# A change to a kernel

A Trainium2 kernel in Tile. Each change is traced through the code before it is run; then its result is given, and at the end why.

## The inputs

From the reference program:

~~~python
D_MODEL = 1024
BATCH = 1
SEQ = 512
DEPTH = 2
GRID_W = 64
CTX_LEN = 256
N_MIXERS = 3
HEAD_DIM = 64
ROPE_BASE = 10000.0
ROPE_PAIRS_PER_AXIS = HEAD_DIM // 4
Q_BLOCK = 128
NORM_EPS = 1e-6
NEG_INF = -1e30
DIFF_HEADS = D_MODEL // (2 * HEAD_DIM)
NA_HEADS = D_MODEL // HEAD_DIM
NA_KH_MAX = 8
NA_KW = 16
SWA_HEADS = D_MODEL // HEAD_DIM
SWA_KV_HEADS = SWA_HEADS // 4
SWA_WINDOW = 128
D_FF = 2816
CONV_W = 3
N_LAYERS_A = (DEPTH + N_MIXERS - 1) // N_MIXERS
N_LAYERS_B = (DEPTH + N_MIXERS - 2) // N_MIXERS
N_LAYERS_C = (DEPTH + N_MIXERS - 3) // N_MIXERS
DEPTH_2 = 1
CHUNK = 64
F_TINY = 1e-30
DN_HEADS = 4
DN_DK = 128
DN_DV = 128
DN_QK = DN_HEADS * DN_DK
DN_V = DN_HEADS * DN_DV
CONV_K = 3
HG_HEADS = 4
HG_DK = 128
HG_DV = 128
HG_K = HG_HEADS * HG_DK
HG_V = HG_HEADS * HG_DV
N_GROUPS = 4
EXPERTS_PER_GROUP = 8
N_EXPERTS = N_GROUPS * EXPERTS_PER_GROUP
TOP_K_IN_GROUP = 2
D_EXPERT = D_MODEL // 2
MOE_BLOCK = 128
N_IN = sum(IN_SIZES)
F32 = jnp.float32
def setup_inputs(seed=0):
    out = dict(first_inputs(seed))
    for name, value in second_inputs(seed + 1).items():
        if name != "x":
            out[name + "_2"] = value
    return out
def setup_inputs(seed=0):
    import zlib
    import numpy as np
    out = dict(_drawn_inputs(seed))
    spreads = {}
    factors = {'ffn_conv_b': 2.927,
     'ctx_2': 6.583,
     'c_ctx_2': 8.0,
     'b_ada_2': 2.958,
     'g_mix_2': 7.435,
     'g_ffn_2': 4.584,
     'g_final_2': 7.38,
     'dn_norm_g_2': 8.0,
     'hg_norm_g_2': 8.0,
     'b_router_grp_2': 37.717,
     'b_router_exp_2': 43.872}
    for name, (base, spread) in spreads.items():
        noise = np.random.default_rng([zlib.crc32(name.encode()), seed]).standard_normal(out[name].shape)
        drawn = base * np.exp(spread * noise) if base else spread * noise
        out[name] = jnp.asarray(drawn.astype(out[name].dtype))
    for name, factor in factors.items():
        out[name] = (out[name] * factor).astype(out[name].dtype)
    return out
~~~

## The kernel

This version passes the check below. Parts that the changes do not touch are left out, as marked.

~~~python
import math
from contextlib import ExitStack
import numpy as np
import concourse.bass as bass
import concourse.tile as tile
from concourse import mybir
F32 = mybir.dt.float32
FR = mybir.dt.float32r
I32 = mybir.dt.int32
OP = mybir.AluOpType
AF = mybir.ActivationFunctionType
AX = mybir.AxisListType
PSUM = bass.MemoryType.PSUM
P = 128
D = 1024
S = 512
C = 256
T = S + C
KD = D // P
DFF = 2816
NPAIR = DFF // P
EPS = 1e-6
LAM_INIT = 0.8 - 0.6 * math.exp(0.0)
class Pack:
    def __init__(self):
        self.off, self.parts, self.n = {}, [], 0
    def add(self, name, a):
        a = np.asarray(a)
        assert a.shape[0] == P and a.ndim == 2, (name, a.shape)
        self.off[name] = (self.n, a.shape[1])
        self.parts.append(a)
        self.n += a.shape[1]
def cols(v):
    v = np.asarray(v).reshape(-1)
    return v.reshape(-1, P).T
def kchunks(w, groups):
    k = w.shape[0] // P
    out = []
    for g in groups:
        sub = w[:, g] if not isinstance(g, slice) else w[:, g]
        out.append(sub.reshape(k, P, -1).transpose(1, 0, 2).reshape(P, -1))
    return np.stack(out)
def vchunks(w, c0):
    out = [rchunks(w[:, c0 + p * 256:c0 + (p + 1) * 256], 4, 256) for p in range(4)]
    return np.concatenate(out)
def rchunks(w, rows, ncol):
    k, n = w.shape[0] // P, w.shape[1]
    out = []
    for r in range(0, k, rows):
        for c in range(0, n, ncol):
            sub = w[r * P:(r + rows) * P, c:c + ncol]
            out.append(sub.reshape(rows, P, ncol).transpose(1, 0, 2).reshape(P, -1))
    return np.stack(out)
def rope_const():
    t = np.arange(S)
    row = (t // 64).astype(np.float32)
    col = (t % 64).astype(np.float32)
    inv = (np.float32(10000.0) ** (-np.arange(16, dtype=np.float32) / np.float32(16))).astype(np.float32)
    cs = np.zeros((P, 2, S), np.float32)
    for p in range(P):
        d = p % 64
        ang = (row if d < 32 else col) * inv[d % 16]
        cs[p, 0] = np.cos(ang)
        cs[p, 1] = np.sin(ang) * (-1.0 if d % 32 < 16 else 1.0)
    return cs.reshape(P, 2 * S)
# ... lines 66 to 72 left out
        st = np.clip(c - 8, 0, 48)
# ... lines 74 to 78 left out
    return np.concatenate(out, axis=2)
# ... lines 80 to 132 left out
NHD = 4
W_QKV, W_BA, W_HQ, W_HF, W_HI, W_Z, W_HZ, W_G = 0, 12, 13, 17, 25, 29, 33, 37
def win_chunks(w):
    sl = lambda c: w[:, c:c + P]
    g = [sl(j * 512 + h * P) for h in range(4) for j in range(3)]
    ba = np.zeros((w.shape[0], P), w.dtype)
    ba[:, :16] = w[:, 2048:2064]
    g.append(ba)
    for base, n in ((2064, 4), (2576, 8), (3600, 4), (1536, 4), (4112, 4), (4624, 16)):
        g += [sl(base + j * P) for j in range(n)]
    return np.concatenate([kchunks(x, [slice(0, P)]) for x in g])
def rows(v):
    return np.repeat(np.asarray(v).reshape(1, -1), P, axis=0)
# ... lines 146 to 169 left out
        lo = (r[:, None] // (2 * s) == r[None, :] // (2 * s)) & (r[:, None] // s > r[None, :] // s)
# ... lines 171 to 181 left out
NE = 32
BIG = 1 << 20
# ... lines 184 to 198 left out
PW = 0.8
def run(g):
    for _ in g:
        pass
# ... lines 203 to 229 left out
def fin(g):
    while True:
        try:
            next(g)
        except StopIteration as e:
            return e.value
def chain(*gs):
    for g in gs:
        yield from g
class Kern:
    def __init__(self, ctx, tc, I, off):
        self.ctx, self.tc, self.nc, self.I, self.off = ctx, tc, tc.nc, I, off
# ... lines 242 to 244 left out
        self.const = ctx.enter_context(tc.tile_pool(name="const", bufs=1))
        self.sm = ctx.enter_context(tc.tile_pool(name="sm", bufs=4))
        self.dram = ctx.enter_context(tc.tile_pool(name="dram", bufs=1, space=bass.MemoryType.DRAM))
# ... lines 248 to 254 left out
        self.ident = self.tl(self.const, [P, P], F32, "ident")
# ... lines 256 to 260 left out
    def tl(self, pool, shape, dt, tag, bufs=None):
        self.uid += 1
        return pool.tile(shape, dt, name=f"{tag}_{self.uid}", tag=tag, bufs=bufs)
    SETS = {AF.Exp: "natural_log_exp_and_others", AF.Ln: "natural_log_exp_and_others",
            AF.Silu: "silu_and_others", AF.Sigmoid: "sigmoid_and_others"}
    def act(self, out, in_, func, **kw):
        nc = self.nc
        want = self.SETS.get(func)
        if want is not None and want != self.cur_set:
            pre = nc.scalar.preload_act_table_set(want).ins
            for n in self.set_users:
                self.nosync(pre, n)
            self.cur_set, self.set_ins, self.set_users = want, pre.name, []
        r = nc.scalar.activation(out, in_, func, **kw)
        if want is not None:
            self.nosync(r.ins, self.set_ins)
            self.set_users.append(r.ins.name)
        return r
    def nosync(self, ins, name):
        self.tc.add_manual_dep(ins, name, mybir.DependencyInfo(
            mybir.DependencyClass.NoSync, mybir.DependencyReason.DATA), reason="order")
    def psum(self, nmm):
        self.pst.close()
        self.nmm = nmm
        self.ps = self.pools(self.pst, f"ps{nmm}", space=PSUM)
    def mm(self):
        return self.tl(self.ps, [P, 512], F32, "mm", self.nmm)
    def big(self):
        return self.tl(self.ps, [P, 1024], F32, "big", 2)
    def v(self, name, j=0, n=None):
        o, w = self.off[name]
        return self.vecs[:, o + j:o + j + (w - j if n is None else n)]
    def pools(self, stack, name, **kw):
        return stack.enter_context(self.tc.tile_pool(name=name, bufs=1, reuse_waits="tile", **kw))
    def load_raw(self, src):
        raw = self.tl(self.wp, [P, 1024], F32, "wraw", 2)[:, :src.shape[-1]]
        self.nc.sync.dma_start(out=raw, in_=src)
        return raw
    def load_w(self, src):
        raw = self.load_raw(src)
        n = src.shape[-1]
        hi = self.tl(self.wp, [P, 1024], FR, "whi", 3)[:, :n]
        lo = self.tl(self.wp, [P, 1024], FR, "wlo", 3)[:, :n]
        self.nc.scalar.activation(hi, raw, AF.Copy)
        self.nc.gpsimd.tensor_tensor(lo, raw, hi.bitcast(F32), op=OP.subtract)
        return hi, lo
    def mm3(self, w, kc, outs, first=True, last=True):
        for _ in self.g_mm3(w, kc, outs, first, last):
            pass
    def g_mm3(self, w, kc, outs, first=True, last=True):
        nc = self.nc
        whi, wlo = w
        nk = len(outs[0][1])
        for k in range(nk):
            sl = kc(k)
            for ps, xs in outs:
                nc.tensor.matmul(ps, whi[:, sl], xs[k][0], start=(first and k == 0), stop=False)
                nc.tensor.matmul(ps, whi[:, sl], xs[k][1], start=False, stop=False)
            for ps, xs in outs:
                nc.tensor.matmul(ps, wlo[:, sl], xs[k][0], start=False, stop=(last and k == nk - 1))
            yield sum(3 * ps.shape[-1] for ps, xs in outs)
    def ada_cond(self, names):
        cc = self.tl(self.const, [P, KD, 32], F32, f"cc{names[0]}")
        self.nc.vector.memset(cc, 0.0)
        for j, n in enumerate(names):
            self.act(cc[:, :, j], self.v(n), AF.Silu)
        return cc
    def ada_begin(self, cc, l, base):
        mod = self.tl(self.const, [P, 48, 2], F32, f"mod{l}")
        return dict(cc=cc, mod=mod, bias=f"ada_b{l}", base=base)
# ... lines 331 to 347 left out
        nc.vector.tensor_tensor(A["mod"][:, 4 * c:4 * c + 4, :],
                                pt[:, :P].rearrange("p (j r) -> p j r", j=4)[:, :, 0:2],
                                b.unsqueeze(2).to_broadcast([P, 4, 2]), op=OP.add)
    def norm_scale(self, mod, sc_idx, gain, which, tag):
        t = self.tl(self.const, [P, KD], F32, tag)
        self.nc.vector.scalar_tensor_tensor(t, mod[:, sc_idx * 8:sc_idx * 8 + 8, which], 1.0, gain,
                                            op0=OP.add, op1=OP.mult)
        return t
    def rstd_of(self, pool, ps, n, inv, tag="rstd"):
        nc = self.nc
        r = self.tl(pool, [P, n if tag == "orstd" else 512], F32, tag, 2)
        self.act(r[:, :n], ps[:, :n], AF.Ln, bias=self.epsb, scale=inv)
        self.act(r[:, :n], r[:, :n], AF.Exp, scale=-0.5)
        return r[:, :n]
    def sumsq(self, pool, src, n):
# ... lines 363 to 377 left out
        return self.rstd_of(pool, ps, n, 1.0 / D)
    def norm_T(self, pool, src, n, scale, shift, hhi, hlo, cm=False):
        nc = self.nc
        r = self.sumsq(pool, src, n)
        for k in range(KD):
# ... lines 383 to 391 left out
            nc.vector.tensor_tensor(hlo[:, k, :n], u, hhi[:, k, :n].bitcast(F32), op=OP.subtract)
    def split(self, hi, lo, src, eng=None):
        nc = self.nc
        nc.scalar.activation(hi, src, AF.Copy)
        (eng or nc.vector).tensor_tensor(lo, src, hi.bitcast(F32), op=OP.subtract)
    def diff_attn(self, hx, hc, xload, mod, extra):
        nc, I = self.nc, self.I
        st = ExitStack()
# ... lines 400 to 418 left out
        V = {}
# ... lines 420 to 517 left out
        QK = {}
        def proj(h):
            yield from proj_qk(h)
            if h % 2 == 0:
                yield from proj_v(h // 2)
# ... lines 523 to 551 left out
    def win_attn(self, hx, hc, xT, mod, filler=None):
        nc, I = self.nc, self.I
        st = ExitStack()
# ... lines 555 to 557 left out
        V, QK, AT = {}, {}, {}
# ... lines 559 to 643 left out
        def proj(t):
            yield from proj_qk(t)
            if t % 2 == 0:
                yield from proj_v(t // 2)
        def attn(t):
            for half in range(2):
                for j in range(2):
                    yield from soft(t, half, j)
                yield from av(t, half)
# ... lines 653 to 667 left out
    def ffn(self, l, hx, hc, xT, cT, mod, extra):
        nc, I = self.nc, self.I
        st = ExitStack()
        fp = self.pools(st, f"ffn{l}")
        streams = [(hx, S, 0)] + ([(hc, C, S)] if hc is not None else [])
        TT = sum(x[1] for x in streams)
        hk = [[(h[0][:, k, :], h[1][:, k, :]) for k in range(KD)] for h, n, o in streams]
        G = 4
# ... lines 676 to 716 left out
        for c0 in range(0, NPAIR, G):
            F = []
# ... lines 719 to 722 left out
        st.close()
    def norm_block(self, l, xT, cT, mod, gain, sci, shi, ctx=True, cm=False):
        st = ExitStack()
        np_ = self.pools(st, f"norm{l}_{sci}")
# ... lines 727 to 738 left out
    def load_xc(self, pool, cpool):
        xT = self.tl(pool, [P, KD, S], F32, "xT", 1)
        cT = self.tl(cpool, [P, KD, C], F32, "cT", 1)
        for g in range(4):
            self.nc.sync.dma_start(out=xT[:, 2 * g:2 * g + 2], in_=self.I["xT"][:, 2 * g:2 * g + 2])
        for g in range(2):
            self.nc.sync.dma_start(out=cT[:, 4 * g:4 * g + 4], in_=self.I["cT"][:, 4 * g:4 * g + 4])
        return xT, cT
    def wtile(self, idx, hk, n):
        w = self.load_w(self.I["w_in"][idx])
        ps = self.mm()
        yield from self.g_mm3(w, lambda k: slice(k * P, (k + 1) * P), [(ps[:, :n], hk)])
        return ps
# ... lines 752 to 775 left out
    def hg_consts(self, pool):
        self.mres = self.tl(pool, [P, 4, P], F32, "mres", 1)
        self.nc.vector.memset(self.mres, 1.0)
        self.nc.vector.memset(self.mres[:, :, 0:1], 0.0)
# ... lines 780 to 782 left out
        def pv(ps):
            return ps[:, :n].rearrange("p (r c) -> p c r", c=64) if x else ps[:, :n]
        def ov(t):
            return t.rearrange("p (c r) -> p c r", r=8) if x else t
# ... lines 787 to 801 left out
        tp = self.mm()
# ... lines 803 to 807 left out
    def hg_main(self, ap, R, S, o_hg=None):
# ... lines 809 to 813 left out
        K, lf = [], []
# ... lines 815 to 860 left out
        if x:
# ... lines 862 to 873 left out
            for i, s in enumerate((64, 32, 16, 8, 4, 2, 1)):
                nb = n // (2 * s)
                D = self.tl(ap, [P, 4, n // 2], F32, "hD", 1)
# ... lines 877 to 889 left out
                E = self.tl(ap, [P, 4, n // 2], F32, "hE", 2)
# ... lines 891 to 920 left out
        st = [S[0], S[1]]
# ... lines 922 to 958 left out
    def dn_proj(self, ap, h, hk, n, x, R):
        nc = self.nc
        for j, nm in enumerate("qkv"):
            if nm == "q" and not x:
                continue
            ps = yield from self.wtile(W_QKV + h * 3 + j, hk, n)
            c = self.tl(ap, [P, n], F32, "d" + nm, self.dn_bufs)
            tap = [self.v(f"dc{t}{nm}", h, 1) for t in range(3)]
            nc.scalar.activation(c, ps[:, :n], AF.Copy, scale=tap[1])
            nc.vector.scalar_tensor_tensor(c[:, 1:], ps[:, :n - 1], tap[0], c[:, 1:], op0=OP.mult, op1=OP.add)
            nc.vector.scalar_tensor_tensor(c[:, :n - 1], ps[:, 1:n], tap[2], c[:, :n - 1], op0=OP.mult, op1=OP.add)
            R[nm, h] = c
    def dn_ba(self, ap, hk, n, G):
# ... lines 972 to 976 left out
        tp = self.mm()
# ... lines 978 to 981 left out
        TG = self.tl(ap, [P, nt, 16], F32, "dTG", 1)
# ... lines 983 to 989 left out
        self.act(e, e, AF.Exp, scale=-1.0)
# ... lines 991 to 1012 left out
        tp = self.mm()
# ... lines 1014 to 1019 left out
    def row(self, ps, gT, r):
        g = slice(r % 4 * 32, r % 4 * 32 + 32)
        self.nc.tensor.matmul(ps, self.sel[g, r // 4], gT[g], start=True, stop=True)
    def dn_pre(self, ap, hs, n, x, R, G, B):
# ... lines 1024 to 1026 left out
        M = nh * 2 * nt
# ... lines 1028 to 1059 left out
        AT = self.tl(ap, [P, M, P], F32, "dAT", 1)
        for hi, h in enumerate(hs):
# ... lines 1062 to 1097 left out
        T = self.tl(ap, [P, M, P], F32, "dT", 1)
        TT = self.tl(ap, [P, M, P], F32, "dTT", 1)
        L = T[:, :half]
        nc.vector.transpose(L.rearrange("p m c -> p (m c)"), AT[:, :half].rearrange("p m c -> p (m c)"))
        NP = 4 * M
# ... lines 1103 to 1135 left out
        bc = lambda m: m.unsqueeze(1).to_broadcast([P, nt, P])
        grp = [(hi, h, d, slice(d * half + hi * nt, d * half + (hi + 1) * nt)) for hi, h in enumerate(hs)
               for d in range(2)]
        def mm4(lhs, rhs):
            ps = self.mm()
            for t in range(nt):
                nc.tensor.matmul(ps[:, t * P:(t + 1) * P], lhs[:, t], rhs[:, t], start=True, stop=True)
            return c3(ps[:, :n])
        for hi, h, d, m in grp:
# ... lines 1145 to 1153 left out
        for hi, h, d, m in grp:
# ... lines 1155 to 1173 left out
    def dn_scan(self, ap, hs, n, x, G, B, S, o_dn=None):
        nc = self.nc
        nt = n // P
        st = {(h, d): (S[h, d] if x else None) for h in hs for d in range(2)}
# ... lines 1178 to 1228 left out
    def ctx_states(self, mod, SD, SH):
        nc, I = self.nc, self.I
        st = ExitStack()
# ... lines 1232 to 1245 left out
        R, G, B = {}, {}, {}
# ... lines 1247 to 1249 left out
        def hg(h):
            Q = {}
            yield from self.hg_proj(ap, h, hk, C, False, Q)
            yield from self.hg_main(ap, Q, [None, None, SH[h, 0], SH[h, 1]])
        def dn():
            yield from self.dn_pre(ap, list(range(4)), C, False, R, G, B)
            yield from self.dn_scan(ap, list(range(4)), C, False, G, B, SD)
# ... lines 1257 to 1260 left out
        st = ExitStack()
# ... lines 1262 to 1278 left out
    def mixer(self, hx, SD, SH, mpool):
        nc, I = self.nc, self.I
        hk = [(hx[0][:, k, :], hx[1][:, k, :]) for k in range(KD)]
        st = ExitStack()
# ... lines 1283 to 1285 left out
        G = {}
        run(self.dn_ba(op, hk, S, G))
        s1 = ExitStack()
# ... lines 1289 to 1292 left out
        Q = [dict() for _ in range(4)]
# ... lines 1294 to 1297 left out
        s1.close()
        s1 = ExitStack()
        ap = self.pools(s1, "dnx")
        self.dn_bufs, self.dn_tb, self.dn_t = 2, 4, 6
        R, B = {}, {}
        def zt(base, o, pool):
            for h in range(4):
                ps = yield from self.wtile(base + h, hk, S)
                s = self.tl(pool, [P, S], F32, "dt", self.dn_t)
                self.act(s, ps, AF.Sigmoid)
                nc.vector.tensor_tensor(s, ps, s, op=OP.mult)
                nc.gpsimd.tensor_tensor(o[:, h], o[:, h], s, op=OP.mult)
# ... lines 1310 to 1313 left out
            def dn():
                yield from self.dn_pre(ap, hs, S, True, R, G, B)
                yield from self.dn_scan(ap, hs, S, True, G, B, SD, o_dn)
            merge(dn(), zt(W_HZ, o_hg, ap) if p == 0 else None, 1.0)
        run(zt(W_Z, o_dn, ap))
        s1.close()
        ap = self.pools(st, "mrg")
        ys = []
        for o, nm in ((o_dn, "yd"), (o_hg, "yh")):
            hi, lo = (self.tl(ap, [P, 4, S], FR, f"{nm}{j}", 1) for j in range(2))
            for h in range(4):
                self.split(hi[:, h], lo[:, h], o[:, h])
            ys.append([(hi[:, k], lo[:, k]) for k in range(4)])
        mp = mpool()
        m = [self.tl(mp, [P, KD, S], FR, f"m{j}", 1) for j in range(2)]
        for d in range(KD):
            acc = None
            for j, nm in enumerate(("dn", "hg")):
                pg = fin(self.wtile(W_G + j * 8 + d, hk, S))
                sg = self.tl(ap, [P, S], F32, f"sg{j}", 2 - j)
                self.act(sg, pg, AF.Sigmoid)
                wb = self.load_w(I["w_" + nm][d])
                pb = self.mm()
                self.mm3(wb, lambda k: slice(k * P, (k + 1) * P), [(pb, ys[j])])
                nc.vector.tensor_tensor(sg, sg, pb, op=OP.mult)
                if j == 0:
                    acc = sg
            nc.gpsimd.tensor_tensor(acc, acc, sg, op=OP.add)
            self.split(m[0][:, d], m[1][:, d], acc)
        st.close()
        return m
    def row_bcast(self, pool, tag, col):
        nc = self.nc
        o = self.tl(pool, [P, D], F32, tag, 1)
        for hf in range(2):
            dg = self.tl(pool, [P, 4, P], F32, "diag", 2)
            for j in range(4):
                nc.gpsimd.tensor_scalar(dg[:, j], self.ident, col(4 * hf + j), 0.0, op0=OP.mult, op1=OP.add)
            ps = self.mm()
            nc.tensor.matmul(ps, self.ones, dg.rearrange("p a b -> p (a b)"), start=True, stop=True)
            nc.scalar.activation(o[:, hf * 512:(hf + 1) * 512], ps, AF.Copy)
        return o
    def moe_begin(self, ctx, mod):
        nc, I = self.nc, self.I
        cp = self.mc = self.pools(ctx, "moec", side="right")
        gs = self.norm_scale(mod, 4, self.v("g_ffn_2"), 0, "gs2")
        mcol = lambda i: (lambda k: mod[:, i * 8 + k, 0:1])
        self.bc = {"g1": self.row_bcast(cp, "bg1", mcol(2)), "gs": self.row_bcast(cp, "bgs", lambda k: gs[:, k:k + 1]),
                   "sh": self.row_bcast(cp, "bsh", mcol(3)), "g2": self.row_bcast(cp, "bg2", mcol(5)),
                   "gf": self.row_bcast(cp, "bgf", lambda k: self.v("g_final_2", k, 1))}
        self.wrt = self.tl(cp, [P, KD, P], F32, "wrt", 1)
        nc.sync.dma_start(out=self.wrt, in_=I["w_rt"].rearrange("p (k n) -> p k n", k=KD))
        self.brt = self.tl(cp, [P, 40], F32, "brt", 1)
        nc.sync.dma_start(out=self.brt, in_=I["b_rt"])
        io = self.tl(cp, [P, 32], I32, "io32i", 1)
        nc.gpsimd.iota(io, [[1, 32]], base=0, channel_multiplier=0)
        self.io32 = self.tl(cp, [P, 32], F32, "io32", 1)
        nc.vector.tensor_copy(self.io32, io)
        self.ust = self.tl(cp, [P, P], F32, "ust", 1)
        nc.vector.tensor_tensor(self.ust, self.cst[:, 2], self.ident, op=OP.subtract)
        self.rec = self.tl(cp, [P, 4, 2, 4], I32, "rec", 1)
        nc.gpsimd.iota(self.rec[:, :, :, 0], [[P, 4], [0, 2]], base=0, channel_multiplier=1)
        nc.gpsimd.iota(self.rec[:, :, :, 1], [[2 * P, 4], [1, 2]], base=0, channel_multiplier=2)
        nc.gpsimd.iota(self.rec[:, :, :, 3], [[0, 4], [0, 2]], base=0, channel_multiplier=0)
        self.tab = self.tl(self.dram, [P * NE, 4], I32, "tab", 1)
        ini = self.tl(cp, [P, NE, 4], I32, "tabi", 1)
        nc.gpsimd.iota(ini, [[4, NE], [1, 4]], base=BIG, channel_multiplier=4 * NE)
        nc.sync.dma_start(out=self.tab.rearrange("(r e) w -> r e w", e=NE), in_=ini)
        self.tabi = ini
        self.hrow = self.tl(self.dram, [S, D], F32, "hrow", 1)
        self.yrow = self.tl(self.dram, [2 * S, D], F32, "yrow", 1)
        self.OH = self.tl(cp, [P, 4, 2, NE], F32, "OH", 1)
        self.RK = self.tl(cp, [P, 4, 2], F32, "RK", 1)
    def out_and_route(self, xp, ap, m, fbt):
        nc, I = self.nc, self.I
        W = []
        for k in range(KD):
            raw = self.tl(ap, [P, D], F32, "woraw", 2)
            nc.sync.dma_start(out=raw, in_=I["w_out"][k])
            hi = self.tl(ap, [P, D], FR, "wohi", KD)
            lo = self.tl(ap, [P, D], FR, "wolo", KD)
            nc.scalar.activation(hi, raw, AF.Copy)
            (nc.vector if k % 2 else nc.gpsimd).tensor_tensor(lo, raw, hi.bitcast(F32), op=OP.subtract)
            W.append((hi, lo))
        self.xt = self.tl(xp, [P, 4, D], F32, "xt", 1)
        cum = None
        for t in range(4):
# ... lines 1401 to 1404 left out
            ssq = self.tl(ap, [P, 2], F32, "ssq", 2)
            for hf in range(2):
                n = slice(hf * 512, (hf + 1) * 512)
                ps = self.mm()
                for k in range(KD):
# ... lines 1410 to 1412 left out
                nc.vector.tensor_tensor(x[:, n], ps, self.bc["g1"][:, n], op=OP.mult)
# ... lines 1414 to 1424 left out
                nc.vector.scalar_tensor_tensor(h[:, n], x[:, n], r, self.bc["gs"][:, n], op0=OP.mult, op1=OP.mult)
                nc.vector.tensor_tensor(h[:, n], h[:, n], self.bc["sh"][:, n], op=OP.add)
# ... lines 1427 to 1461 left out
            nc.vector.tensor_tensor(gs, tp2[:, 0:1], tp2[:, 1:2], op=OP.add)
            nc.vector.reciprocal(gs, gs)
            nc.vector.tensor_scalar(tp2, tp2, den[:, 0:1], gs, op0=OP.mult, op1=OP.mult)
            nc.vector.tensor_copy(self.rec[:, t, :, 2].bitcast(F32), tp2)
            oh = self.OH[:, t]
            for j in range(2):
                nc.vector.tensor_scalar(oh[:, j], self.io32, ef[:, j:j + 1], None, op0=OP.is_equal)
            both = sm("both", 32)
            nc.vector.tensor_tensor(both, oh[:, 0], oh[:, 1], op=OP.add)
# ... lines 1471 to 1482 left out
            for j in range(2):
                nc.vector.tensor_tensor(mx, oh[:, j], pr[:, :32], op=OP.mult)
                nc.vector.tensor_reduce(rk[:, j:j + 1], mx, axis=AX.X, op=OP.add)
            sf, si = sm("sf", 2), self.tl(ap, [P, 2], I32, "si", 4)
            nc.vector.scalar_tensor_tensor(sf, rk, 32.0, ef, op0=OP.mult, op1=OP.add)
            nc.vector.tensor_copy(si, sf)
            for j in range(2):
                nc.gpsimd.indirect_dma_start(
                    out=self.tab, out_offset=bass.IndirectOffsetOnAxis(ap=si[:, j:j + 1], axis=0),
                    in_=self.rec[:, t, j], in_offset=None, bounds_check=P * NE - 1, oob_is_err=False)
        pc = self.mm()
        nc.tensor.matmul(pc[:, :32], self.ones, cum, start=True, stop=True)
# ... lines 1495 to 1497 left out
        nc.vector.tensor_scalar(ov[:, :32], self.cnt, -128.0, 0.0, op0=OP.add, op1=OP.max)
        nc.vector.tensor_reduce(ov[:, 32:], ov[:, :32], axis=AX.X, op=OP.add)
        self.ovi = self.tl(self.mc, [P, 1], I32, "ovi", 1)
        nc.vector.tensor_copy(self.ovi, ov[:, 32:])
    def split_w(self, pool, raw, i):
        nc = self.nc
        r = raw[:, i * 1024:(i + 1) * 1024]
        hi = self.tl(pool, [P, 1024], FR, "ehi", self.ehi_bufs)
        lo = self.tl(pool, [P, 1024], FR, "elo", self.ehi_bufs)
        nc.scalar.activation(hi, r, AF.Copy)
        self.nsp += 1
        if self.nsp % 3:
            nc.vector.tensor_tensor(lo, r, hi.bitcast(F32), op=OP.subtract)
        else:
            nc.gpsimd.tensor_tensor(lo, r, hi.bitcast(F32), op=OP.subtract)
        return hi, lo
    def gather(self, pool, xg, tb):
        self.nc.gpsimd.indirect_dma_start(
            out=xg, out_offset=None, in_=self.hrow, in_offset=bass.IndirectOffsetOnAxis(ap=tb[:, 0:1], axis=0),
            bounds_check=S - 1, oob_is_err=False)
    def block(self, pool, xg, tb, load):
        nc = self.nc
        xhi = self.tl(pool, [P, KD, P], FR, "xhi", 2)
        xlo = self.tl(pool, [P, KD, P], FR, "xlo", 2)
        for hf in range(2):
            tp = self.mm()
            for k in range(4):
                nc.tensor.transpose(tp[:, k * P:(k + 1) * P], xg[:, (4 * hf + k) * P:(4 * hf + k + 1) * P], self.ident)
            self.split(xhi[:, 4 * hf:4 * hf + 4], xlo[:, 4 * hf:4 * hf + 4], tp.rearrange("p (k q) -> p k q", k=4))
        pg, pu = self.mm(), self.mm()
        for k in range(KD):
            if k % 2 == 0:
                raw = load(k // 2)
            hi, lo = self.split_w(pool, raw, k % 2)
            st, sp = k == 0, k == KD - 1
            for a, w, s0, s1 in ((xhi, hi, st, False), (xhi, lo, False, False), (xlo, hi, False, sp)):
                nc.tensor.matmul(pg, a[:, k], w[:, :512], start=s0, stop=s1)
                nc.tensor.matmul(pu, a[:, k], w[:, 512:], start=s0, stop=s1)
        f = self.tl(pool, [P, 512], F32, "ef", 2)
        self.act(f, pg, AF.Silu)
        nc.vector.tensor_tensor(f, f, pu, op=OP.mult)
        tp = self.mm()
        for k in range(4):
            nc.tensor.transpose(tp[:, k * P:(k + 1) * P], f[:, k * P:(k + 1) * P], self.ident)
        fhi = self.tl(pool, [P, 4, P], FR, "fhi", 2)
        flo = self.tl(pool, [P, 4, P], FR, "flo", 2)
        self.split(fhi, flo, tp.rearrange("p (k q) -> p k q", k=4))
        py = [self.mm(), self.mm()]
        for k in range(4):
            if k % 2 == 0:
                raw = load(4 + k // 2)
            hi, lo = self.split_w(pool, raw, k % 2)
            st, sp = k == 0, k == 3
            for a, w, s0, s1 in ((fhi, hi, st, False), (fhi, lo, False, False), (flo, hi, False, sp)):
                for n in range(2):
                    nc.tensor.matmul(py[n], a[:, k], w[:, n * 512:(n + 1) * 512], start=s0, stop=s1)
        y = self.tl(pool, [P, D], F32, "ey", 2)
        gate = tb[:, 2:3].bitcast(F32)
        nc.scalar.activation(y[:, :512], py[0], AF.Copy, scale=gate)
        nc.vector.tensor_scalar(y[:, 512:], py[1], gate, None, op0=OP.mult)
        nc.gpsimd.indirect_dma_start(
            out=self.yrow, out_offset=bass.IndirectOffsetOnAxis(ap=tb[:, 1:2], axis=0), in_=y, in_offset=None,
            bounds_check=2 * S - 1, oob_is_err=False)
    def moe(self, ctx, out):
        nc, I = self.nc, self.I
        st = ExitStack()
        ep = self.pools(st, "moe")
        self.ehi_bufs, self.eraw_bufs, self.nsp = 3, 8, 0
        xgs = [self.tl(ep, [P, D], F32, f"xg{i}", 1) for i in range(3)]
        for x in xgs:
            nc.gpsimd.memset(x, 0.0)
        tb = self.tl(ep, [P, NE, 4], I32, "tb", 1)
        nc.sync.dma_start(out=tb, in_=self.tab.rearrange("(r e) w -> r e w", e=NE))
        ix = self.tl(ep, [P, NE, 4], I32, "ix", 1)
        nc.vector.tensor_copy(ix, tb)
        def load(e, c):
            raw = self.tl(ep, [P, 2048], F32, "eraw", self.eraw_bufs)
            nc.sync.dma_start(out=raw, in_=I["w_exp"][e, c])
            return raw
        self.gather(ep, xgs[0], ix[:, 0])
        for e in range(NE):
            if e + 1 < NE:
                self.gather(ep, xgs[(e + 1) % 3], ix[:, e + 1])
            self.block(ep, xgs[e % 3], ix[:, e], lambda c: load(e, c))
        n = nc.values_load(self.ovi[0:1, 0:1], min_val=0, max_val=2 * S)
        self.cur_set, self.set_users = None, []
        with self.tc.If(n > 0):
            self.overflow(ep, xgs)
        self.cur_set, self.set_users = None, []
        for t in range(4):
            yy = self.tl(ep, [P, 2, D], F32, "eraw", self.eraw_bufs)
            nc.sync.dma_start(out=yy, in_=self.yrow[t * 256:(t + 1) * 256].rearrange("(p j) d -> p j d", j=2))
            x = self.xt[:, t]
            y0 = yy[:, 0]
            nc.vector.tensor_tensor(y0, y0, yy[:, 1], op=OP.add)
            nc.gpsimd.tensor_tensor(y0, y0, self.bc["g2"], op=OP.mult)
            nc.vector.tensor_tensor(x, x, y0, op=OP.add)
            ss = self.tl(ep, [P, 1], F32, "fss", 2)
            nc.scalar.activation(y0, x, AF.Square, accum_out=ss)
            self.act(ss, ss, AF.Ln, bias=self.epsb, scale=1.0 / D)
            self.act(ss, ss, AF.Exp, scale=-0.5)
            nc.vector.scalar_tensor_tensor(y0, x, ss, self.bc["gf"], op0=OP.mult, op1=OP.mult)
            nc.sync.dma_start(out=out[t * P:(t + 1) * P], in_=y0)
        st.close()
    def overflow(self, ep, xgs):
        nc, I = self.nc, self.I
        NX = 8
        sm = lambda tag, w, dt=F32: self.tl(ep, [P, w], dt, tag, 1)
        def above(dst, tmp, src):
            nc.vector.tensor_scalar(dst, src, 128.0, None, op0=OP.is_ge)
            for v in (256.0, 384.0):
                nc.vector.tensor_scalar(tmp, src, v, None, op0=OP.is_ge)
                nc.vector.tensor_tensor(dst, dst, tmp, op=OP.add)
        ex, end, start, tmp, cm = sm("vex", 32), sm("vend", 32), sm("vst", 32), sm("vtm", 32), sm("vcm", 32)
        nc.vector.tensor_scalar(cm, self.cnt, -1.0, None, op0=OP.add)
        above(ex, tmp, cm)
        one = sm("vone", 32)
        nc.vector.memset(one, 1.0)
        nc.vector.tensor_tensor_scan(end, one, ex, 0.0, op0=OP.mult, op1=OP.add)
        nc.vector.tensor_tensor(start, end, ex, op=OP.subtract)
        xe = sm("vxe", NX)
        for x in range(NX):
            nc.vector.tensor_scalar(tmp, end, float(x), None, op0=OP.is_le)
            nc.vector.tensor_reduce(xe[:, x:x + 1], tmp, axis=AX.X, op=OP.add)
        pi = sm("vpi", 6, I32)
        nc.gpsimd.iota(pi, [[P, 6]], base=0, channel_multiplier=1)
        pf = sm("vpf", 6)
        nc.vector.tensor_copy(pf, pi)
        wf = self.tl(ep, [P, NX, 6], F32, "vwf", 1)
        wi = self.tl(ep, [P, NX, 6], I32, "vwi", 1)
        nc.vector.scalar_tensor_tensor(wf, xe.unsqueeze(2).to_broadcast([P, NX, 6]), 6.0 * P,
                                       pf.unsqueeze(1).to_broadcast([P, NX, 6]), op0=OP.mult, op1=OP.add)
        nc.vector.tensor_copy(wi, wf)
        xtab = self.tl(self.dram, [P * NX, 4], I32, "xtab", 1)
        nc.sync.dma_start(out=xtab.rearrange("(r e) w -> r e w", e=NX), in_=self.tabi[:, :NX])
        q, r, s, si = sm("vq", 2), sm("vr", 2), sm("vs", 2), sm("vsi", 2, I32)
        t2 = sm("vt2", 2)
        for t in range(4):
            rk = self.RK[:, t]
            above(q, t2, rk)
            for j in range(2):
                nc.vector.tensor_tensor(tmp, self.OH[:, t, j], start, op=OP.mult)
                nc.vector.tensor_reduce(s[:, j:j + 1], tmp, axis=AX.X, op=OP.add)
            nc.vector.scalar_tensor_tensor(r, q, -128.0, rk, op0=OP.mult, op1=OP.add)
            nc.vector.scalar_tensor_tensor(s, r, float(NX), s, op0=OP.mult, op1=OP.add)
            nc.vector.tensor_tensor(s, s, q, op=OP.add)
            nc.vector.tensor_scalar(q, q, 0.0, float(BIG), op0=OP.is_equal, op1=OP.mult)
            nc.vector.scalar_tensor_tensor(s, s, -1.0, q, op0=OP.add, op1=OP.add)
            nc.vector.tensor_copy(si, s)
            for j in range(2):
                nc.gpsimd.indirect_dma_start(
                    out=xtab, out_offset=bass.IndirectOffsetOnAxis(ap=si[:, j:j + 1], axis=0),
                    in_=self.rec[:, t, j], in_offset=None, bounds_check=P * NX - 1, oob_is_err=False)
        tb = self.tl(ep, [P, NX, 4], I32, "vtb", 1)
        nc.sync.dma_start(out=tb, in_=xtab.rearrange("(r e) w -> r e w", e=NX))
        wrows = I["w_exp"].rearrange("e c p n -> (e c p) n")
        for x in range(NX - 1):
            def load(c):
                raw = self.tl(ep, [P, 2048], F32, "eraw", self.eraw_bufs)
                nc.vector.memset(raw, 0.0)
                nc.gpsimd.indirect_dma_start(
                    out=raw, out_offset=None, in_=wrows,
                    in_offset=bass.IndirectOffsetOnAxis(ap=wi[:, x, c:c + 1], axis=0),
                    bounds_check=NE * 6 * P - 1, oob_is_err=False)
                return raw
            self.gather(ep, xgs[x % 3], tb[:, x])
            self.block(ep, xgs[x % 3], tb[:, x], load)
def build(tc, I, off, out):
    with ExitStack() as ctx:
        K = Kern(ctx, tc, I, off)
        nc = tc.nc
        c1, c2 = K.ada_cond(("c0", "c1")), K.ada_cond(("c2", "cc2"))
        A = [K.ada_begin(c1, 0, 0), K.ada_begin(c1, 1, 48), K.ada_begin(c2, 2, 96)]
        mod = [a["mod"] for a in A]
        st = ExitStack()
        xp0 = K.pools(st, "x0")
        xT, cT = K.load_xc(xp0, xp0)
        for c in range(4):
            K.ada_chunk(A[0], c)
        hx, hc = K.norm_block(0, xT, cT, mod[0], "norm_mix0", 1, 0)
        st.close()
        cst, xst = ExitStack(), ExitStack()
        def xload():
            xp = K.pools(xst, "xp", side="right")
            return K.load_xc(xp, K.pools(cst, "cp", side="right"))
        xT, cT = K.diff_attn(hx, hc, xload, mod[0], lambda h: K.ada_chunk(A[0], h + 4))
        hx, hc = K.norm_block(0, xT, cT, mod[0], "norm_ffn0", 4, 3)
        K.ffn(0, hx, hc, xT, cT, mod[0], lambda j: K.ada_chunk(A[1], j // 2) if j % 2 == 0 and j < 22 else None)
        K.ada_chunk(A[1], 11)
        hx, hc = K.norm_block(1, xT, cT, mod[1], "norm_mix1", 1, 0, cm=True)
        cst.close()
        K.win_attn(hx, hc, xT, mod[1])
        hx, _ = K.norm_block(1, xT, cT, mod[1], "norm_ffn1", 4, 3, ctx=False)
        K.ffn(1, hx, None, xT, None, mod[1], lambda j: K.ada_chunk(A[2], j // 2) if j % 2 == 0 and j < 22 else None)
        K.ada_chunk(A[2], 11)
        K.hst.close()
        K.psum(8)
        b2st = ExitStack()
        b2p = K.pools(b2st, "b2c")
        SD = {(h, d): K.tl(b2p, [P, P], F32, f"SD{h}{d}") for h in range(4) for d in range(2)}
        K.b2_consts(b2p)
        SH = {(h, d): K.tl(b2p, [P, P], F32, f"SH{h}{d}") for h in range(4) for d in range(2)}
        K.ctx_states(mod[2], SD, SH)
        hxst = ExitStack()
        hp = K.pools(hxst, "hx2")
        hx = [K.tl(hp, [P, KD, S], FR, f"hx2{j}", 1) for j in range(2)]
        fbt = K.close_first(xT, hx, mod[2])
        xst.close()
        mst = ExitStack()
        def mpool():
            K.moe_begin(ctx, mod[2])
            return K.pools(mst, "m", side="right")
        m = K.mixer(hx, SD, SH, mpool)
        hxst.close()
        b2st.close()
        K.wst.close()
        xp = K.pools(ctx, "xt")
        s2 = ExitStack()
        K.out_and_route(xp, K.pools(s2, "wo"), m, fbt)
        s2.close()
        mst.close()
        K.moe(ctx, out)
def kernel(**inputs):
    import concourse.bacc as bacc
# ... lines 1722 to 1725 left out
    for n, v in a.items():
        v = np.ascontiguousarray(v)
        arrays[f"in_{n}_dram"] = v
        I[n] = nc.dram_tensor(f"in_{n}_dram", v.shape, mybir.dt.from_np(v.dtype), kind="ExternalInput").ap()
    out = nc.dram_tensor("out_0_dram", (1, S, D), F32, kind="ExternalOutput").ap()
# ... lines 1731 to 1735 left out
~~~

## The check

Each version is built for the chip and then run in the instruction-level simulator with its race detector on. The run must end, and the outputs must be finite and agree with the reference within bounds. A version can fail by a data race, a semaphore race, a deadlock, NaN or inf, wrong values, a read of memory that it has not written, or a refusal by the build. The simulator fills memory that was never written with NaN and refuses most reads of bytes that still belong to an earlier tile. Tile gives a tile its slot at its first write; tiles of one tag take their slots in the order in which the code first writes them, while other ready work may be reordered; a deadlock over slots is found when the kernel is built.

## Change 1, to the kernel above

~~~diff
--- before.py
+++ after.py
@@ -1342,26 +1342,28 @@
             self.split(m[0][:, d], m[1][:, d], acc)
         st.close()
         return m
-    def row_bcast(self, pool, tag, col):
+    def row_bcast(self, pool, tmp, tag, col):
         nc = self.nc
         o = self.tl(pool, [P, D], F32, tag, 1)
         for hf in range(2):
-            dg = self.tl(pool, [P, 4, P], F32, "diag", 2)
+            dg = self.tl(tmp, [P, 4, P], F32, "diag", 2)
             for j in range(4):
                 nc.gpsimd.tensor_scalar(dg[:, j], self.ident, col(4 * hf + j), 0.0, op0=OP.mult, op1=OP.add)
             ps = self.mm()
             nc.tensor.matmul(ps, self.ones, dg.rearrange("p a b -> p (a b)"), start=True, stop=True)
             nc.scalar.activation(o[:, hf * 512:(hf + 1) * 512], ps, AF.Copy)
         return o
-    def moe_begin(self, ctx, mod):
+    def moe_begin(self, ctx, tctx, mod):
         nc, I = self.nc, self.I
         cp = self.mc = self.pools(ctx, "moec", side="right")
+        tp = self.pools(tctx, "moet", side="right")
         gs = self.norm_scale(mod, 4, self.v("g_ffn_2"), 0, "gs2")
         mcol = lambda i: (lambda k: mod[:, i * 8 + k, 0:1])
-        self.bc = {"g1": self.row_bcast(cp, "bg1", mcol(2)), "gs": self.row_bcast(cp, "bgs", lambda k: gs[:, k:k + 1]),
-                   "sh": self.row_bcast(cp, "bsh", mcol(3)), "g2": self.row_bcast(cp, "bg2", mcol(5)),
-                   "gf": self.row_bcast(cp, "bgf", lambda k: self.v("g_final_2", k, 1))}
-        self.wrt = self.tl(cp, [P, KD, P], F32, "wrt", 1)
+        bc = lambda pool, tag, col: self.row_bcast(pool, tp, tag, col)
+        self.bc = {"g1": bc(tp, "bg1", mcol(2)), "gs": bc(tp, "bgs", lambda k: gs[:, k:k + 1]),
+                   "sh": bc(tp, "bsh", mcol(3)), "g2": bc(cp, "bg2", mcol(5)),
+                   "gf": bc(cp, "bgf", lambda k: self.v("g_final_2", k, 1))}
+        self.wrt = self.tl(tp, [P, KD, P], F32, "wrt", 1)
         nc.sync.dma_start(out=self.wrt, in_=I["w_rt"].rearrange("p (k n) -> p k n", k=KD))
         self.brt = self.tl(cp, [P, 40], F32, "brt", 1)
         nc.sync.dma_start(out=self.brt, in_=I["b_rt"])
@@ -1506,79 +1508,124 @@
         lo = self.tl(pool, [P, 1024], FR, "elo", self.ehi_bufs)
         nc.scalar.activation(hi, r, AF.Copy)
         self.nsp += 1
-        if self.nsp % 3:
-            nc.vector.tensor_tensor(lo, r, hi.bitcast(F32), op=OP.subtract)
-        else:
-            nc.gpsimd.tensor_tensor(lo, r, hi.bitcast(F32), op=OP.subtract)
+        e = nc.vector if self.nsp % 3 else nc.gpsimd
+        e.tensor_tensor(lo, r, hi.bitcast(F32), op=OP.subtract)
         return hi, lo
-    def gather(self, pool, xg, tb):
+    def gather(self, xg, tb):
         self.nc.gpsimd.indirect_dma_start(
             out=xg, out_offset=None, in_=self.hrow, in_offset=bass.IndirectOffsetOnAxis(ap=tb[:, 0:1], axis=0),
             bounds_check=S - 1, oob_is_err=False)
-    def block(self, pool, xg, tb, load):
-        nc = self.nc
-        xhi = self.tl(pool, [P, KD, P], FR, "xhi", 2)
-        xlo = self.tl(pool, [P, KD, P], FR, "xlo", 2)
-        for hf in range(2):
+    def blocks(self, ep, xgs, tbs, load):
+        nc = self.nc
+        nb = len(tbs)
+        seq = []
+        for b in range(nb + 1):
+            if b < nb:
+                seq += [(b, k) for k in range(KD)]
+            if b:
+                seq += [(b - 1, KD + k) for k in range(4)]
+        conv, raws, state = [], {}, {}
+        X, F, GU, Y = {}, {}, {}, {}
+        def convert(upto):
+            while len(conv) < min(upto, len(seq)):
+                b, k = seq[len(conv)]
+                if k % 2 == 0:
+                    raws[0] = load(b, k // 2)
+                conv.append(self.split_w(ep, raws[0], k % 2))
+        def x_in(b):
+            xhi = self.tl(ep, [P, KD, P], FR, "xhi", 2)
+            xlo = self.tl(ep, [P, KD, P], FR, "xlo", 2)
+            xg = xgs[b % len(xgs)]
+            for hf in range(2):
+                tp = self.mm()
+                for k in range(4):
+                    nc.tensor.transpose(tp[:, k * P:(k + 1) * P], xg[:, (4 * hf + k) * P:(4 * hf + k + 1) * P], self.ident)
+                self.split(xhi[:, 4 * hf:4 * hf + 4], xlo[:, 4 * hf:4 * hf + 4], tp.rearrange("p (k q) -> p k q", k=4))
+            X[b] = xhi, xlo
+        def gate(b):
+            pg, pu = GU.pop(b)
+            f = self.tl(ep, [P, 512], F32, "ef", 2)
+            self.act(f, pg, AF.Silu)
+            nc.vector.tensor_tensor(f, f, pu, op=OP.mult)
+            F[b] = f
+        def f_in(b):
+            f = F[b]
             tp = self.mm()
             for k in range(4):
-                nc.tensor.transpose(tp[:, k * P:(k + 1) * P], xg[:, (4 * hf + k) * P:(4 * hf + k + 1) * P], self.ident)
-            self.split(xhi[:, 4 * hf:4 * hf + 4], xlo[:, 4 * hf:4 * hf + 4], tp.rearrange("p (k q) -> p k q", k=4))
-        pg, pu = self.mm(), self.mm()
-        for k in range(KD):
-            if k % 2 == 0:
-                raw = load(k // 2)
-            hi, lo = self.split_w(pool, raw, k % 2)
-            st, sp = k == 0, k == KD - 1
-            for a, w, s0, s1 in ((xhi, hi, st, False), (xhi, lo, False, False), (xlo, hi, False, sp)):
-                nc.tensor.matmul(pg, a[:, k], w[:, :512], start=s0, stop=s1)
-                nc.tensor.matmul(pu, a[:, k], w[:, 512:], start=s0, stop=s1)
-        f = self.tl(pool, [P, 512], F32, "ef", 2)
-        self.act(f, pg, AF.Silu)
-        nc.vector.tensor_tensor(f, f, pu, op=OP.mult)
-        tp = self.mm()
-        for k in range(4):
-            nc.tensor.transpose(tp[:, k * P:(k + 1) * P], f[:, k * P:(k + 1) * P], self.ident)
-        fhi = self.tl(pool, [P, 4, P], FR, "fhi", 2)
-        flo = self.tl(pool, [P, 4, P], FR, "flo", 2)
-        self.split(fhi, flo, tp.rearrange("p (k q) -> p k q", k=4))
-        py = [self.mm(), self.mm()]
-        for k in range(4):
-            if k % 2 == 0:
-                raw = load(4 + k // 2)
-            hi, lo = self.split_w(pool, raw, k % 2)
-            st, sp = k == 0, k == 3
-            for a, w, s0, s1 in ((fhi, hi, st, False), (fhi, lo, False, False), (flo, hi, False, sp)):
-                for n in range(2):
-                    nc.tensor.matmul(py[n], a[:, k], w[:, n * 512:(n + 1) * 512], start=s0, stop=s1)
-        y = self.tl(pool, [P, D], F32, "ey", 2)
-        gate = tb[:, 2:3].bitcast(F32)
-        nc.scalar.activation(y[:, :512], py[0], AF.Copy, scale=gate)
-        nc.vector.tensor_scalar(y[:, 512:], py[1], gate, None, op0=OP.mult)
-        nc.gpsimd.indirect_dma_start(
-            out=self.yrow, out_offset=bass.IndirectOffsetOnAxis(ap=tb[:, 1:2], axis=0), in_=y, in_offset=None,
-            bounds_check=2 * S - 1, oob_is_err=False)
+                nc.tensor.transpose(tp[:, k * P:(k + 1) * P], f[:, k * P:(k + 1) * P], self.ident)
+            fhi = self.tl(ep, [P, 4, P], FR, "fhi", 2)
+            flo = self.tl(ep, [P, 4, P], FR, "flo", 2)
+            self.split(fhi, flo, tp.rearrange("p (k q) -> p k q", k=4))
+            F[b] = fhi, flo
+        def y_out(b):
+            py = Y.pop(b)
+            y = self.tl(ep, [P, D], F32, "ey", 2)
+            g = tbs[b][:, 2:3].bitcast(F32)
+            nc.scalar.activation(y[:, :512], py[0], AF.Copy, scale=g)
+            nc.vector.tensor_scalar(y[:, 512:], py[1], g, None, op0=OP.mult)
+            return y
+        def scatter(b, y):
+            nc.gpsimd.indirect_dma_start(
+                out=self.yrow, out_offset=bass.IndirectOffsetOnAxis(ap=tbs[b][:, 1:2], axis=0), in_=y, in_offset=None,
+                bounds_check=2 * S - 1, oob_is_err=False)
+        def ahead(b):
+            if b < nb:
+                self.gather(xgs[b % len(xgs)], tbs[b])
+        ahead(0)
+        ahead(1)
+        convert(self.ehi_bufs - 1)
+        x_in(0)
+        y = None
+        for i, (b, k) in enumerate(seq):
+            hi, lo = conv[i]
+            convert(i + self.ehi_bufs)
+            if k < KD:
+                if k == 0:
+                    GU[b] = self.mm(), self.mm()
+                xhi, xlo = X[b]
+                st, sp = k == 0, k == KD - 1
+                for a, w, s0, s1 in ((xhi, hi, st, False), (xhi, lo, False, False), (xlo, hi, False, sp)):
+                    for n in range(2):
+                        nc.tensor.matmul(GU[b][n], a[:, k], w[:, n * 512:(n + 1) * 512], start=s0, stop=s1)
+                if k == 2 and y is not None:
+                    scatter(b - 2, y)
+                    y = None
+                if k == KD - 1:
+                    gate(b)
+                    ahead(b + 2)
+                    if b + 1 < nb:
+                        x_in(b + 1)
+                    if b == 0:
+                        f_in(0)
+            else:
+                k -= KD
+                if k == 0:
+                    Y[b] = self.mm(), self.mm()
+                fhi, flo = F[b]
+                st, sp = k == 0, k == 3
+                for a, w, s0, s1 in ((fhi, hi, st, False), (fhi, lo, False, False), (flo, hi, False, sp)):
+                    for n in range(2):
+                        nc.tensor.matmul(Y[b][n], a[:, k], w[:, n * 512:(n + 1) * 512], start=s0, stop=s1)
+                if k == 3:
+                    y = y_out(b)
+                    if b + 1 < nb:
+                        f_in(b + 1)
+        scatter(nb - 1, y)
     def moe(self, ctx, out):
         nc, I = self.nc, self.I
         st = ExitStack()
         ep = self.pools(st, "moe")
-        self.ehi_bufs, self.eraw_bufs, self.nsp = 3, 8, 0
+        self.ehi_bufs, self.eraw_bufs, self.nsp = 5, 7, 0
         xgs = [self.tl(ep, [P, D], F32, f"xg{i}", 1) for i in range(3)]
         for x in xgs:
             nc.gpsimd.memset(x, 0.0)
         tb = self.tl(ep, [P, NE, 4], I32, "tb", 1)
         nc.sync.dma_start(out=tb, in_=self.tab.rearrange("(r e) w -> r e w", e=NE))
-        ix = self.tl(ep, [P, NE, 4], I32, "ix", 1)
-        nc.vector.tensor_copy(ix, tb)
         def load(e, c):
             raw = self.tl(ep, [P, 2048], F32, "eraw", self.eraw_bufs)
             nc.sync.dma_start(out=raw, in_=I["w_exp"][e, c])
             return raw
-        self.gather(ep, xgs[0], ix[:, 0])
-        for e in range(NE):
-            if e + 1 < NE:
-                self.gather(ep, xgs[(e + 1) % 3], ix[:, e + 1])
-            self.block(ep, xgs[e % 3], ix[:, e], lambda c: load(e, c))
+        self.blocks(ep, xgs, [tb[:, e] for e in range(NE)], load)
         n = nc.values_load(self.ovi[0:1, 0:1], min_val=0, max_val=2 * S)
         self.cur_set, self.set_users = None, []
         with self.tc.If(n > 0):
@@ -1651,17 +1698,14 @@
         tb = self.tl(ep, [P, NX, 4], I32, "vtb", 1)
         nc.sync.dma_start(out=tb, in_=xtab.rearrange("(r e) w -> r e w", e=NX))
         wrows = I["w_exp"].rearrange("e c p n -> (e c p) n")
-        for x in range(NX - 1):
-            def load(c):
-                raw = self.tl(ep, [P, 2048], F32, "eraw", self.eraw_bufs)
-                nc.vector.memset(raw, 0.0)
-                nc.gpsimd.indirect_dma_start(
-                    out=raw, out_offset=None, in_=wrows,
-                    in_offset=bass.IndirectOffsetOnAxis(ap=wi[:, x, c:c + 1], axis=0),
-                    bounds_check=NE * 6 * P - 1, oob_is_err=False)
-                return raw
-            self.gather(ep, xgs[x % 3], tb[:, x])
-            self.block(ep, xgs[x % 3], tb[:, x], load)
+        def load(x, c):
+            raw = self.tl(ep, [P, 2048], F32, "eraw", self.eraw_bufs)
+            nc.vector.memset(raw, 0.0)
+            nc.gpsimd.indirect_dma_start(
+                out=raw, out_offset=None, in_=wrows, in_offset=bass.IndirectOffsetOnAxis(ap=wi[:, x, c:c + 1], axis=0),
+                bounds_check=NE * 6 * P - 1, oob_is_err=False)
+            return raw
+        self.blocks(ep, xgs, [tb[:, x] for x in range(NX - 1)], load)
 def build(tc, I, off, out):
     with ExitStack() as ctx:
         K = Kern(ctx, tc, I, off)
@@ -1705,7 +1749,7 @@
         xst.close()
         mst = ExitStack()
         def mpool():
-            K.moe_begin(ctx, mod[2])
+            K.moe_begin(ctx, mst, mod[2])
             return K.pools(mst, "m", side="right")
         m = K.mixer(hx, SD, SH, mpool)
         hxst.close()
~~~

### Trace

1. The hunks, in order.
 - `row_bcast`/`moe_begin`: a new right-side pool "moet" on `mst` takes "diag", "bg1", "bgs", "bsh" and "wrt". "bg2" and "bgf" stay in "moec".
 - `split_w`: the same engine choice in a shorter form.
 - `gather` loses its pool argument.
 - `block` becomes `blocks`, a software pipeline over all experts. It uses tags xhi, xlo, ehi, elo, ef, fhi, flo and ey, and PSUM tag "mm".
 - `moe`: `ehi_bufs` 3 to 5, `eraw_bufs` 8 to 7. `ix` is gone, so `tb` is used directly.
 - `overflow`: seven blocks go through `blocks`, with `load(x, c)`.
 - `build`: passes `mst` into `moe_begin`.

2. Pool lifetimes. "moec" opens on `ctx`, "moet" on `mst`, and then "m" on `mst`, all on the right. `mst.close()` closes "m", then "moet", while "moec" stays below. Are g1, gs, sh or wrt read after that close? The printed readers of g1, gs and sh sit in `out_and_route`, which runs before `mst.close()`. The final loop of `moe` reads only `self.bc["g2"]` and `self.bc["gf"]`, both in "moec". The readers of `wrt` are on omitted lines, and `moe` and `overflow` do not name it. The order is sound.

3. Space in `moe`. ehi and elo grow by 2 * 2 * 4 KiB = 16 KiB, eraw shrinks by 8 KiB, and `ix` gives back 512 bytes. The net is +7.5 KiB. Three 4 KiB rows, the 4 KiB wrt and two 2 KiB diag tiles leave "moec", which is 20 KiB. During the mixer the same tiles are live as before. Nothing printed grows.

4. Weight order. `seq` is (0,0..7), (1,0..7), (0,8..11), (2,0..7), (1,8..11), ..., (31,0..7), (30,8..11), (31,8..11). Every run starts at an even k, so `raws[0]` is reloaded for each pair. k = 8 and 10 give c = 4 and 5, matching the old `load(4 + k // 2)`. Does `convert` overwrite a live slot? It first makes items 0..3. At i = 0, `convert(5)` adds item 4, filling slots 0..4. At i = 1, item 5 takes the slot of item 0, whose six matmuls are already in the code. At i = 20, item 24 replaces item 19. Five slots match five live items.

5. raw tiles. Each is read by two `split_w` calls just after its load, and a later load waits on those through its slot. In `overflow`, the Pool instructions ahead of a load are earlier conversions. Their lo slots wait on matmuls already issued and not on anything behind that load. No wait cycle forms.

6. X path. `ahead(0)` and `ahead(1)` fill xg0 and xg1. After `gate(0)`, `ahead(2)` fills xg2. After `gate(1)`, `ahead(3)` refills xg0, last read by `x_in(0)`. `x_in(2)` then reads xg2. The xgs are zeroed by memset first, so skipped rows are finite. Tile orders the gather after the transposes that read the tile.

7. PSUM. GU[b] takes two of eight banks, `x_in` two, `f_in` one and Y two. Each `start=True` of GU and Y opens its own whole-bank tile, and the PSUM page's clearing rule applies per bank, so none of these groups clears another. `GU.pop(b)` and `Y.pop(b)` come after the last matmul of each. Allocation order follows code order and each reader precedes the eighth later tile.

8. F path. `f_in(0)` follows `gate(0)`. `gate(1)` sets F[1] = f while F[0] holds the split pair for the down matmuls. After down(0), `f_in(1)` converts F[1]. For block 31, `f_in(31)` runs at the end of down(30), before down(31). All are defined before use.

9. Removal of `ix`. `tb` is I32 and fully written by the DMA from `self.tab`. Column 0 is the gather index, column 1 the scatter index, and column 2 the gate via bitcast. Tile tracks the DMA write against these reads. The operands keep their dtype.

10. Output path. What issues each scatter? In the gate/up branch: `if k == 2 and y is not None: scatter(b - 2, y)`. After the loop: `scatter(nb - 1, y)`.
 - First trips: down(0) sets y to y0. At (2,2), `scatter(0, y)` runs.
 - Middle: down(14) sets y14, and (16,2) scatters 14.
 - Last: at (31,2), `scatter(29, y)` runs and y is None. Down(30) at k == 3 sets `y = y_out(30)`. The next items are (31,8..11), which take the else branch, where no scatter exists. At k == 3, `y = y_out(31)` replaces the reference. The closing call is `scatter(31, y)`.
 Is there another scatter with b = 30? It would need an item (32,2), but `if b < nb` bars it. So expert 30's result is computed into an "ey" tile and never stored. The same count in `overflow`, with nb = 7, drops block 5.

11. Who else writes those rows of `yrow`? `self.yrow` is a fresh DRAM tile without an initial fill in the printed code. Its rows are 2 * token + slot, since rec column 1 is made by `iota` with base 2P per t and step 1 over j. Each pair has one row, written only by its expert's block. Overflow blocks serve only ranks of 128 and above. Rows of the first 128 pairs routed to expert 30 have no writer.

12. Who reads them? `yy` loads `self.yrow[t * 256:(t + 1) * 256]` in full. The unwritten rows still hold the simulator's NaN fill. `nc.vector.tensor_tensor(y0, y0, yy[:, 1], op=OP.add)` works on what that load brings, and x, the squared sum and the output row depend on it. Gating happened earlier in `y_out`, so nothing masks a missing row.

13. Does any token choose expert 30? There are 1024 pairs over 32 experts, about 32 each on average. The router biases are scaled up and the selection lines are partly omitted, so an empty expert 30 is possible but not shown. With one token or more, the miss happens on every schedule.

14. Weighing. Pools, slots, banks and gathers closed. The one fault is the lost scatter of the second-to-last block, independent of timing. The rows come from NaN-filled DRAM and are not bytes of an earlier tile, so the forecast is that NaN appears in the final sum and output. Naming the same event as a never-written read is the nearest alternative. An expert 30 with no tokens would let the version through.

Verdict before the run: it produces NaN or inf (chance of passing: 9 in 100).

### Result

The version produced NaN or inf.

~~~text
NonfiniteError: yrow_4762_24502 has 3072 nan elements, 1.171875%
~~~

## Trying a fix

Steps 10 to 12 found it. The 3072 NaN elements of `yrow_4762_24502` are three rows of 1024; at 1.171875% they are counted over 262144, one 256-row load. The down branch must store the pending block before replacing `y`; this also mends `overflow`.

~~~diff
--- before.py
+++ after.py
@@ -1608,4 +1608,6 @@
                         nc.tensor.matmul(Y[b][n], a[:, k], w[:, n * 512:(n + 1) * 512], start=s0, stop=s1)
                 if k == 3:
+                    if y is not None:
+                        scatter(b - 1, y)
                     y = y_out(b)
                     if b + 1 < nb:
~~~

The new call fires only at the last block: earlier, `y` is None at k == 3 because the gate branch has already stored it. There it stores block 30, or block 5 in `overflow`, before the closing call stores the last one. Each block is then stored once. No tile, bank or slot is added, and the two "ey" slots suffice. The remaining risk is a value or race fault hidden behind the NaN. Chance of passing: 90 in 100.

The patched version passed the check.

The run confirms that the patch, which was not run on a chip, cures the fault; it gives up nothing of the change. The cause's "must store" is too strong as to place: block 30's tile could also be kept under its own name and stored after the loop. At block 0, `y` is None at k == 3 because nothing is pending yet, not because the gate branch has stored it. Whether the run entered `overflow` is not shown, so the mend there rests on the code.

## Why change 1 failed

The rule comes from the code: each `yrow` row that serves a routed pair has a single writer, the block of its expert, and the final loop reads every row, so each block's result has to be stored, and must not lose its only name before that. Before the change `block` issued its scatter right after computing `y`, so no result was pending across blocks. A chip (not run) would be harmed too: the final loop would add whatever DRAM held in those rows.

The trace in hindsight. The forecast was right. Step 10 decided it, by running the last trips of `seq` and finding no item (32,2); steps 11 and 12, which hold, carried the missing rows to the final read. Step 5 is too narrow: in `overflow` the Pool instructions ahead of a load also include the gathers and scatters, which likewise wait only on work issued before them, so its conclusion stands. Step 14 places the NaN in the final sum and output, while the message reports it in `yrow`, which is loaded before that sum.

Step 13 left open whether any token chooses expert 30, since selection lines are left out. The NaN rows settle that rows are missing, and by the code they are those of expert 30, or of block 5 of `overflow` if the run entered it; the message names no expert. The patched version's pass settles that pools, slots and gathers of the main path held in the simulator. The loss in `overflow` is a second instance of the fault, mended by the same lines.

To carry over. When a loop is turned into a software pipeline whose store is deferred through one variable, list the items after the last deferred store and check that each pending result is stored, or kept under another name until it is, before the variable is rebound, above all for the second-to-last block.
